# A change to a kernel

A Trainium2 kernel in raw Bass for eight cores. Each change is traced through the code before it is run; then its result is given, and at the end why.

## The inputs

From the reference program:

~~~python
D_MODEL = 1024
BATCH = 8
SEQ = 2048
DEPTH = 4
DEC_BATCH = 128
DEC_SEQ = 4
PAST_LEN = 16384
PAGE_SIZE = 128
N_AB = (DEPTH + 1) // 2
N_C = DEPTH // 2
D_POOL = D_MODEL // 2
POOL_WINDOWS = (2, 4, 8, 16)
N_POOL_GROUPS = len(POOL_WINDOWS)
POOL_GROUP = D_POOL // N_POOL_GROUPS
POOL_HIST = max(POOL_WINDOWS) - 1
D_GMLP = D_MODEL // 2
GMLP_CHUNK = 128
H_GMLP = 4
GMLP_HEAD = D_GMLP // H_GMLP
D_IN_AB = D_POOL + 2 * D_GMLP
D_MIX_AB = D_POOL + D_GMLP
D_CONV = D_MODEL
CONV_WIDTH = 31
CONV_HIST = CONV_WIDTH - 1
D_FF = 4 * D_MODEL
EPS = 1e-6
kernel_name = 'pool_gmlp_conformer_hybrid_step'
def setup_inputs(seed: int = 0) -> dict:
    key = jax.random.key(seed)
    ks = jax.random.split(key, 24)
    f32 = jnp.float32
    def nrm(k, shape, s):
        return s * jax.random.normal(k, shape, f32)
    return {
        'x_prompt': nrm(ks[0], (BATCH, SEQ, D_MODEL), 1.0),
        'x_sample': nrm(ks[1], (DEC_BATCH, DEC_SEQ, D_MODEL), 1.0),
        'state_pool': nrm(ks[2], (N_AB, DEC_BATCH, POOL_HIST, D_POOL), 1.0),
        'state_conv': nrm(ks[3], (N_C, DEC_BATCH, CONV_HIST, D_CONV), 0.5),
        'norm_mix': 1.0 + nrm(ks[4], (DEPTH, D_MODEL), 0.02),
        'norm_ffn': 1.0 + nrm(ks[5], (DEPTH, D_MODEL), 0.02),
        'norm_final': 1.0 + nrm(ks[6], (D_MODEL,), 0.02),
        'ab_w_in': nrm(ks[7], (N_AB, D_MODEL, D_IN_AB), D_MODEL ** -0.5),
        'ab_pool_w': nrm(ks[8], (N_AB, N_POOL_GROUPS, POOL_GROUP, POOL_GROUP), POOL_GROUP ** -0.5),
        'ab_pool_scale': 1.0 + nrm(ks[9], (N_AB, D_POOL), 0.02),
        'ab_ln_g': 1.0 + nrm(ks[10], (N_AB, D_GMLP), 0.02),
        'ab_ln_b': nrm(ks[11], (N_AB, D_GMLP), 0.02),
        'ab_ws': nrm(ks[12], (N_AB, H_GMLP, GMLP_CHUNK, GMLP_CHUNK), GMLP_CHUNK ** -0.5),
        'ab_bs': 1.0 + nrm(ks[13], (N_AB, H_GMLP, GMLP_CHUNK), 0.02),
        'ab_w_out': nrm(ks[14], (N_AB, D_MIX_AB, D_MODEL), D_MIX_AB ** -0.5),
        'c_w_pw1': nrm(ks[15], (N_C, D_MODEL, 2 * D_CONV), D_MODEL ** -0.5),
        'c_w_dw': nrm(ks[16], (N_C, CONV_WIDTH, D_CONV), CONV_WIDTH ** -0.5),
        'c_b_dw': nrm(ks[17], (N_C, D_CONV), 0.02),
        'c_ln_g': 1.0 + nrm(ks[18], (N_C, D_CONV), 0.02),
        'c_ln_b': nrm(ks[19], (N_C, D_CONV), 0.02),
        'c_w_pw2': nrm(ks[20], (N_C, D_CONV, D_MODEL), D_CONV ** -0.5),
        'ffn_w1': nrm(ks[21], (DEPTH, D_MODEL, D_FF), D_MODEL ** -0.5),
        'ffn_w2': nrm(ks[22], (DEPTH, D_FF, D_MODEL), D_FF ** -0.5),
    }
~~~

## The kernel

This version passes the check below. Parts that the changes do not touch are left out, as marked.

~~~python
import numpy as np
import concourse.bass as bass
import concourse.mybir as mybir
from concourse.bass_utils import run_bass_kernel_spmd
F32 = mybir.dt.float32
BF16 = mybir.dt.bfloat16
U8 = mybir.dt.uint8
AF = mybir.ActivationFunctionType
ALU = mybir.AluOpType
NCORES = 8
D = 1024
SEQ = 2048
NS = 64
NSEQ = 16
NTOK = SEQ + NS
DEPTH = 4
# ... lines 17 to 33 left out
PC_GLB = 248
# ... lines 35 to 41 left out
    def up(self, key, by=1):
        self.n += by
        self.points[key] = self.n
        return self.sem, by
    def at(self, key):
        return self.sem, self.points.get(key, 0) if self.points.get("counting") else self.points[key]
# ... lines 48 to 51 left out
    def wait_ge(self, sem, val):
        if val > self.seen.get(sem.name, 0):
            self.seen[sem.name] = val
            self.e.wait_ge(sem, val)
# ... lines 56 to 58 left out
        self.of = {}
        self.freed = {}
    def take(self, key, freed, b=None):
# ... lines 62 to 64 left out
        before = self.freed.get(b)
        self.freed[b] = freed
        self.of[key] = b
# ... lines 68 to 70 left out
        self.x0, self.n = x0, n
TILES = [Tile(512 * t, 512) for t in range(4)] + [Tile(SEQ, NS)]
def write_program(tables):
# ... lines 74 to 106 left out
    ncs_old = dout("ncs_old", [2, NSEQ, 26, D])
    ncs_new = dout("ncs_new", [2, 128, 8, NS])
    gv = dout("gv", [2, NS, 512])
    PE, ACT, DVE, POOL, SP = (Engine(e) for e in (nc.tensor, nc.scalar, nc.vector, nc.gpsimd, nc.sync))
# ... lines 111 to 117 stand in the diff
    d_hc, d_shs, d_gl, d_pw2, d_sos = (signal(n) for n in ("d_hc", "d_shs", "d_gl", "d_pw2", "d_sos"))
    d_wP = [signal("d_wP%d" % j) for j in range(2)]
    d_sh = [[signal("d_sh%d_%d" % (c, j)) for j in range(2)] for c in range(8)]
    d_ev = [signal("d_ev%d" % j) for j in range(NEV)]
    d_y = signal("d_y")
    ssum = signal("ssum")
    hacc, oacc = signal("hacc"), signal("oacc")
    vacc, aacc, uacc, macc, gacc, pacc, rsum = (signal(n) for n in ("vacc", "aacc", "uacc", "macc", "gacc", "pacc", "rsum"))
    sacc, cacc, conv, lsum, csum = (signal(n) for n in ("sacc", "cacc", "conv", "lsum", "csum"))
    squared, logged, rooted = signal("squared"), signal("logged"), signal("rooted")
    relued, vgelu, acopied, ugelu, vlog, vroot, pmixed = (
        signal(n) for n in ("relued", "vgelu", "acopied", "ugelu", "vlog", "vroot", "pmixed"))
    sigm, stgs, convw, convsq, meansq, silued, clog, croot = (
        signal(n) for n in ("sigm", "stgs", "convw", "convsq", "meansq", "silued", "clog", "croot"))
    warmed = signal("warmed")
    ready, added, normed, hid, xnew = (signal(n) for n in ("ready", "added", "normed", "hid", "xnew"))
    vstat, vnorm, pooledr, gpart, gated = (signal(n) for n in ("vstat", "vnorm", "pooledr", "gpart", "gated"))
# ... lines 135 to 138 left out
    X = sb("X", [128, 8, NTOK])
    A = sb("A", [128, 8 * NTOK], BF16)
    Av = A[:].rearrange("p (c t) -> p c t", t=NTOK)
    ring = sb("ring", [128, 4, PAGE], BF16)
    pcols = sb("pcols_sb", [128, PC_N])
    ones_b = sb("ones_b", [128, 128], BF16)
    mean_b = sb("mean_b", [128, 128], BF16)
    blk8 = sb("blk8_sb", [128, 16, 8], BF16)
    eps_t, warm = sb("eps_t", [128, 1]), sb("warm", [128, 1])
# ... lines 148 to 150 left out
    psum = nc.alloc_psum_tensor("psum", [128, 8, 512], F32)
    banks = Banks()
# ... lines 153 to 161 left out
    def rview(s, off, k, n):
        return ring[:, s, off:off + k * n].rearrange("p (k n) -> p k n", n=n)
    def pc(col):
        return pcols[:, col:col + 1]
    hids = [wview(20480 + 8192 * j, [8, 512], BF16) for j in range(2)]
    rbs = [wview(36864 + 2048 * j, [512], F32) for j in range(2)]
    Cst = wview(0, [4, 128], F32)
# ... lines 169 to 195 left out
    rs = [wview(16384 + 2048 * j, [512], F32) for j in range(2)]
# ... lines 197 to 200 left out
    VA, U, OUT = 1, 2, 3
# ... lines 202 to 207 left out
    PSS = 3
# ... lines 209 to 211 left out
        return 5 + 2 * (t % 2)
    AB_NORMS = {0: {0: [("a", 0, 1)], 1: [("a", 0, 2)], 2: [("a", 0, 3), ("a", 0, 4)], 3: [("f", 0, 0)], 4: [("f", 0, 1)]},
                2: {0: [("a", 2, 3)], 1: [("a", 2, 4)], 2: [("f", 2, 0)], 3: [("f", 2, 1)], 4: [("f", 2, 2)]}}
# ... lines 215 to 226 stand in the diff
                return "c", l + 1, ti - 2
        return None
    big_norms = [("a", 0, 0)]
    for l in range(DEPTH):
        if l % 2 == 0:
# ... lines 232 to 238 stand in the diff
    small_norms = [(k, l, 4) for l in range(DEPTH) for k in ("c" if l % 2 else "a", "f")] + [("y", 3, 4)]
    norm_before.update(zip(small_norms[1:], small_norms))
    def norm_dst(key):
        t = TILES[key[2]]
        if key[0] == "c":
            return hs[key[2] % 2] if key[2] < 4 else hs_s
        return Av[:, :, t.x0:t.x0 + t.n]
# ... lines 246 to 249 left out
    def x_ready(key, half=1):
        kind, l, t = key
        if kind == "f":
            return xnew.at(("p", l, t, 7))
# ... lines 254 to 260 stand in the diff
    def by8(ap):
        return ap.rearrange("p (q s) -> p q s", q=8)
    def smp(ap):
        return ap.rearrange("p (c t) -> p c t", t=NS)
# ... lines 265 to 267 left out
        for j in range(NEV):
            eng.wait_ge(*d_ev[j].at((l, max(b for b in range(blk + 1) if b % NEV == j))))
    def last_x(l, t):
# ... lines 271 to 278 stand in the diff
            if t == 1:
                SP.wait_ge(*d_w[VA][0].at((0, "va")))
# ... lines 281 to 299 stand in the diff
            SP.wait_ge(*d_st.at((l, "s")))
        for l in (1, 3):
            SP.wait_ge(*d_gl.at((l, "p")))
        SP.wait_ge(*d_old.at(3))
    def sp_ab_params(l):
# ... lines 305 to 307 left out
        for dst, src in ((Cst, bs_d[i].partition_broadcast(128)), (maskT, maskT_d), (bdmask, bdmask_d),
                         (invcnt, invcnt_d)):
            SP.e.dma_start(out=dst, in_=src).then_inc(*d_abp.up(l, 16))
    def sp_ab(l):
        i = l // 2
        SP.e.dma_start(out=nps_old[i], in_=sp_tm[i, :, 4:15, :]).then_inc(*d_old.up(l, 16))
        SP.wait_ge(*vnorm.at((l, 3, 3)))
        SP.e.dma_start(out=lng_bc, in_=lng_d[i].partition_broadcast(128)).then_inc(*d_lnbc.up(l, 16))
        SP.e.dma_start(out=lnb_bc, in_=lnb_d[i].partition_broadcast(128)).then_inc(*d_lnbc.up(l, 16))
# ... lines 317 to 327 left out
        SP.e.dma_start(out=nps_new[i].rearrange("(c p) t -> p c t", p=128), in_=a_cmp).then_inc(*d_st.up((l, "s"), 16))
        SP.wait_ge(*vnorm.at((l, 4, "gv")))
        SP.e.dma_start(out=gv[i], in_=vf[:NS, 0, :]).then_inc(*d_gv.up(l, 16))
    def sp_c(l):
        i = l // 2
        SP.e.dma_start(out=ncs_old[i], in_=sc_tm[i, :, 4:30, :]).then_inc(*d_old.up(l, 16))
        SP.wait_ge(*glu.at((l, 4, 7)))
        SP.e.dma_start(out=ncs_new[i], in_=gl).then_inc(*d_gl.up((l, "s"), 16))
# ... lines 336 to 364 left out
        POOL.e.dma_start(out=dst, in_=src).then_inc(*d_w[page][j].up(key, 16))
# ... lines 366 to 381 left out
    def load_out(l):
        load(OUT, 0, (l, "out"), rview(OUT, 0, 8, D), w_out_d[l // 2].rearrange("(kc p) n -> p kc n", p=128))
    def load_pw1(l, j):
        load(PW1[j], 0, (l, "pw1"), rview(PW1[j], 0, 8, D),
             w_pw1_d[l // 2].rearrange("(kc p) n -> p kc n", p=128)[:, :, j * D:(j + 1) * D])
# ... lines 387 to 396 stand in the diff
            (pool_ab if l % 2 == 0 else pool_c)(l)
            if l % 2 == 0:
                POOL.wait_ge(*aacc.at((l, 4, 3)))
# ... lines 400 to 403 left out
                POOL.wait_ge(*pacc.at(("p", l, 4, 7)))
# ... lines 405 to 436 left out
    def pool_ws(l):
        i = l // 2
        if l > 0:
            POOL.wait_ge(*csum.at(("p", l - 1, 4, 7)))
        POOL.e.dma_start(out=wmT, in_=wsT_d[i].rearrange("h s t -> s h t")).then_inc(*d_ws.up(l, 16))
        POOL.e.dma_start(out=wmTs, in_=wsTs_d[i].rearrange("h s t -> s h t")).then_inc(*d_ws.up(l, 16))
# ... lines 443 to 446 left out
        for T in range(5):
# ... lines 448 to 484 left out
        POOL.e.dma_start(out=wPs[c % 2], in_=wP_d[l // 2, :, 8 * c:8 * c + 8, :]).then_inc(*d_wP[c % 2].up((l, c), 16))
# ... lines 486 to 492 left out
        POOL.e.dma_start(out=gsP[:, :, 0:4, :], in_=scP[i]).then_inc(*d_hc.up(l, 16))
# ... lines 494 to 499 left out
        POOL.e.dma_start(out=pw2[:, 0:6, :], in_=pw2_v[:, 0:6, :]).then_inc(*d_pw2.up((l, 0), 16))
        for c in range(2, 8):
            POOL.wait_ge(*built.at((l, 8 * c - 9)))
            load_wP(l, c)
        conv_landed(POOL, l, NB - 1)
        POOL.e.dma_start(out=pw2[:, 6:8, :], in_=pw2_v[:, 6:8, :]).then_inc(*d_pw2.up((l, 1), 16))
# ... lines 506 to 512 stand in the diff
    def pe_take(key, sig, point, b=None):
        b, before = banks.take(key, (sig, point), b)
        if before:
            PE.wait_ge(*before[0].at(before[1]))
        return b
    def pe_norm(key):
        n = TILES[key[2]].n
# ... lines 520 to 525 stand in the diff
        return ins
    def pe_project(acc, key, w, ti):
        t = TILES[ti]
        for o in range(8):
            if ti < 4 or o == 0:
                b = pe_take(key + (o if ti < 4 else 7,), xnew, key + (o if ti < 4 else 7,))
            cols = psum[:, b, :] if ti < 4 else smp(psum[:, b, :])[:, o, :]
            ins = mm8(cols, lambda k: w[:, k, o * 128:(o + 1) * 128], lambda k: Av[:, k, t.x0:t.x0 + t.n])
            if ti < 4 or o == 7:
                ins.then_inc(*acc.up(key + (o,)))
    def pe_ffn(l):
        def hidden(q, ti):
            t, p, key = TILES[ti], w1_page(l, q), ffn_norm(l, q, ti)
            w1 = rview(p, 0, 8, 1024)
            for j in range(8):
                if key and ti < 4 and j == 7:
                    pe_norm(key)
                if l % 2 == 0 and q == 0 and ti == 0 and j == 4:
                    pe_ab_gate(l, 4)
                    pe_ab_mix(l, 4)
                if ti < 4 or j == 0:
                    b = pe_take(("h", l, q, ti, j if ti < 4 else 7), hid, (l, q, ti, j if ti < 4 else 7))
                if j % 4 == 0:
                    PE.wait_ge(*d_w[p][j // 4].at((l, "w1", q)))
                    PE.wait_ge(*normed.at(("f", l, ti, 7)))
                cols = psum[:, b, :] if ti < 4 else smp(psum[:, b, :])[:, j, :]
# ... lines 552 to 561 stand in the diff
                if key and o == 5:
                    pe_norm(key)
                point = ("o", l, q, ti, o if ti < 4 else 7)
                if ti < 4 or o == 0:
                    b = pe_take(point, xnew, point)
                cols = psum[:, b, :] if ti < 4 else smp(psum[:, b, :])[:, o, :]
# ... lines 568 to 586 stand in the diff
            if T < 4:
                b = pe_take(("g", l, T, hd), gpart, (l, T, hd))
                for k2 in range(4):
                    ins = PE.e.matmul(psum[:, b, 128 * k2:128 * k2 + 128], lhsT=zb[:, k2, hd * 128:(hd + 1) * 128],
                                      rhs=wmT[:, hd, :], start=(k2 == 0), stop=(k2 == 3), skip_group_check=True)
                ins.then_inc(*gacc.up((l, T, hd)))
                continue
            if hd == 0:
                b = pe_take(("g", l, 4, 3), gpart, (l, 4, 3))
            ins = PE.e.matmul(smp(psum[:, b, :])[:, hd, :], lhsT=zb[:NS, 0, hd * 128:(hd + 1) * 128], rhs=wmTs[:, hd, :],
                              start=(hd == 0), stop=(hd == 3), skip_group_check=True)
            if hd == 3:
                ins.then_inc(*gacc.up((l, 4, 3)))
    def pe_ab_mix(l, T):
        t, pw = TILES[T], rview(U, 4096, 4, 128)
        PE.wait_ge(*d_w[U][1].at((l, "u")))
        for g in range(4):
# ... lines 604 to 606 left out
            ins = PE.e.matmul(psum[:, b, :] if T < 4 else smp(psum[:, b, :])[:, g, :], lhsT=pw[:, g, :],
                              rhs=Av[:, g, t.x0:t.x0 + t.n], start=True, stop=True, skip_group_check=True)
            ins.then_inc(*macc.up((l, T, g)))
    def pe_ab(l):
        w_v, w_a, w_u = rview(VA, 0, 8, 512), rview(VA, 4096, 8, 512), rview(U, 0, 8, 512)
        def four(acc, name, freed, T, w, mix=False):
            t = TILES[T]
            for c in range(4):
                if mix and c == 2 and T < 4:
                    pe_ab_mix(l, T - 1)
                if T < 4:
                    b = pe_take((name, l, T, c), freed, (l, T, c))
                elif c == 0:
                    b = pe_take((name, l, 4, 3), freed, (l, "cmp") if freed is acopied else (l, 4, 3))
                cols = psum[:, b, :] if T < 4 else smp(psum[:, b, :])[:, c, :]
                ins = mm8(cols, lambda k: w[:, k, c * 128:(c + 1) * 128], lambda k: Av[:, k, t.x0:t.x0 + t.n])
                if T < 4 or c == 3:
# ... lines 624 to 662 stand in the diff
            t, h = TILES[ti], norm_dst(("c", l, ti))
            for c in range(8):
                if ti in C_NORM and c == 5:
                    pe_norm(("c", l, C_NORM[ti]))
# ... lines 667 to 677 left out
                ins = mm8(o2, lambda k: w_s[:, k, c * 128:(c + 1) * 128], lambda k: h[:, k, :])
                if ti < 4 or c == 7:
                    ins.then_inc(*sacc.up((l, ti, c)))
                ins = mm8(o1, lambda k: w_c[:, k, c * 128:(c + 1) * 128], lambda k: h[:, k, :])
                if ti < 4 or c == 7:
                    ins.then_inc(*cacc.up((l, ti, c)))
        def sums(c, pair):
            for t in pair:
# ... lines 686 to 689 left out
                PE.e.matmul(psum[:, ps_mean(t), :], lhsT=mean_b[:], rhs=cvb[t % 2], start=(c == 0), stop=(c == 7),
                            skip_group_check=True)
                PE.wait_ge(*convsq.at((l, t, c)))
                PE.e.matmul(psum[:, ps_sq(t), :], lhsT=mean_b[:], rhs=sqb[t % 2], start=(c == 0), stop=(c == 7),
                            skip_group_check=True).then_inc(*lsum.up((l, t, c)))
# ... lines 695 to 697 left out
        for blk in range(NB):
# ... lines 699 to 711 left out
            for d in range(ND):
                ins = PE.e.matmul(psum[:, PSS, 16 * (blk % 32):16 * (blk % 32) + 16], lhsT=dg[:, d, :],
# ... lines 714 to 719 left out
        def group(t, o, b=None):
            b = pe_take(("p", l, t, o), xnew, ("p", l, t, o), b)
            for k in range(8):
# ... lines 723 to 725 left out
                ins = PE.e.matmul(psum[:, b, :], lhsT=pw2[:, k, o * 128:(o + 1) * 128],
# ... lines 727 to 733 left out
        banks.n = 0
        for o in range(8):
            if o == 4:
# ... lines 737 to 739 left out
                for x, src in ((0, cvb_s), (1, sqb_s)):
                    for c in range(8):
                        ins = PE.e.matmul(psum[:, b, NS * x:NS * x + NS], lhsT=mean_b[:], rhs=src[:, c, :], start=(c == 0),
                                          stop=(c == 7), skip_group_check=True)
                ins.then_inc(*lsum.up((l, "s")))
# ... lines 745 to 748 left out
            group(3, o)
        PE.wait_ge(*silued.at((l, 4, 7)))
        pe_project(csum, ("p", l, 4), pw2, 4)
# ... lines 752 to 759 stand in the diff
            act_ffn(l)
    def act_squares(key, half):
        t = TILES[key[2]]
        lo, hi = (4 * half, 4 * half + 4) if t.n == 512 else (0, 8)
        if half and t.n < 512:
            return
        ACT.wait_ge(*x_ready(key, half))
        if key[0] == "c" and key[2] < 2:
            ACT.wait_ge(*d_st.at((key[1] - 1, "s")))
        ACT.e.activation(out=norm_dst(key)[:, lo:hi, :], in_=X[:, lo:hi, t.x0:t.x0 + t.n], func=AF.Square
                         ).then_inc(*squared.up(key + (hi,)))
    def act_log(key):
        n = TILES[key[2]].n
        ACT.wait_ge(*ssum.at(key))
        if key in norm_before:
            ACT.wait_ge(*normed.at(norm_before[key] + (7,)))
        ACT.e.activation(out=norm_rt(key)[:, :n], in_=psum[:, banks.of[("n",) + key], :n], func=AF.Ln, scale=1.0 / D,
                         bias=eps_t[:, 0:1]).then_inc(*logged.up(key))
    def act_exp(key):
        ACT.wait_ge(*logged.at(key))
        ACT.e.activation(out=norm_rt(key), in_=norm_rt(key), func=AF.Exp, scale=-0.5).then_inc(*rooted.up(key))
    def act_root(key):
# ... lines 782 to 788 stand in the diff
            if n == 0 and l % 2 == 0:
                ACT.wait_ge(*gated.at((l, 3, 3)))
            if n >= 2:
                ACT.wait_ge(*hid.at((l,) + evictions[n - 2]))
            ACT.e.activation(out=rbs[n % 2], in_=psum[:, banks.of["h", l, q, ti, j], :], func=AF.Relu
                             ).then_inc(*relued.up((l, q, ti, j)))
# ... lines 795 to 798 left out
            if key:
                if j == 0 or ti == 4:
                    act_squares(key, 0)
                if j == 1 or ti == 4:
                    act_squares(key, 1)
# ... lines 804 to 814 stand in the diff
            ACT.wait_ge(*macc.at((l, T, g)))
            ps = psum[:, banks.of["m", l, T, g], :] if T < 4 else smp(psum[:, banks.of["m", l, 4, 3], :])[:, g, :]
            ACT.e.activation(out=Av[:, g, t.x0:t.x0 + t.n], in_=ps, func=AF.Identity, scale=pc(PC_PSCALE + l // 2 * 4 + g)
                             ).then_inc(*pmixed.up((l, T, g)))
    def act_ab(l):
        ACT.wait_ge(*d_const.at("pcols"))
        def gelu_u(T):
            for c in range(4) if T < 4 else [3]:
                ACT.wait_ge(*uacc.at((l, T, c)))
                if T == 4:
                    ACT.wait_ge(*gacc.at((l, 3, 3)))
                elif T:
                    ACT.wait_ge(*gated.at((l, T - 1, c)))
                if T < 4:
                    out, ps = u[:, c, :], psum[:, banks.of["u", l, T, c], :]
                else:
                    out, ps = u_s, smp(psum[:, banks.of["u", l, 4, 3], :])[:, 0:4, :]
                ACT.e.activation(out=out, in_=ps, func=AF.Gelu).then_inc(*ugelu.up((l, T, c)))
# ... lines 833 to 839 stand in the diff
            for k2 in range(ns):
                ACT.wait_ge(*vacc.at((l, T, k2)))
                if T:
                    ACT.wait_ge(*vnorm.at((l, T - 1, k2)))
                ACT.e.activation(out=vf[:m, k2, :], in_=psum[:m, banks.of["v", l, T, k2], :], func=AF.Gelu
                                 ).then_inc(*vgelu.up((l, T, k2)))
            if T == 4:
                act_ab_mix(l, 3)
                gelu_u(4)
                ACT.wait_ge(*aacc.at((l, 4, 3)))
                ACT.wait_ge(*d_hist.at(l))
                ps = smp(psum[:, banks.of["a", l, 4, 3], :])[:, 0:4, :]
                ACT.e.activation(out=as_ext[:, :, :, 15:19], in_=ps.rearrange("p c (s j) -> p c s j", j=4), func=AF.Copy
                                 ).then_inc(*acopied.up((l, 4)))
                ACT.e.activation(out=a_cmp, in_=ps, func=AF.Copy).then_inc(*acopied.up((l, "cmp")))
            else:
                for c in range(4):
                    if T and c == 2:
                        act_ab_mix(l, T - 1)
                    ACT.wait_ge(*aacc.at((l, T, c)))
                    if T:
                        ACT.wait_ge(*pooledr.at((l, T - 1, c)))
# ... lines 862 to 876 stand in the diff
            else:
                act_squares(keys[0], 0)
                act_squares(keys[0], 1)
    def act_c(l):
        i = l // 2
        n = 0
        for ti in MIXT:
# ... lines 884 to 928 left out
        def roots(tiles):
            for t in tiles:
                ACT.wait_ge(*cstat.at((l, t)))
                ACT.e.activation(out=rs[t % 2], in_=rs[t % 2], func=AF.Ln, bias=eps_t[:, 0:1]).then_inc(*clog.up((l, t)))
            for t in tiles:
                ACT.wait_ge(*clog.at((l, t)))
                ACT.e.activation(out=rs[t % 2], in_=rs[t % 2], func=AF.Exp, scale=-0.5).then_inc(*croot.up((l, t)))
        def silu(t, c):
            ACT.wait_ge(*cnorm.at((l, t, c // 2)))
            ACT.e.activation(out=by8(Av[:, c, 512 * t:512 * t + 512]), in_=cv(c, t), func=AF.Silu,
                             scale=pc(PC_CLG + 8 * i + c), bias=pc(PC_CLB + 8 * i + c)).then_inc(*silued.up((l, t, c)))
        def preload(func, key):
# ... lines 941 to 947 stand in the diff
        roots((1,))
        preload(AF.Silu, [(l, "silu"), (l, "ln")])
        for c in range(8):
# ... lines 951 to 974 left out
        for c in range(8):
            ACT.wait_ge(*cnorm.at((l, "s")))
            ACT.e.activation(out=Av[:, c, SEQ:NTOK], in_=Ds[:, c, :], func=AF.Silu,
                             scale=pc(PC_CLG + 8 * i + c), bias=pc(PC_CLB + 8 * i + c)).then_inc(*silued.up((l, 4, c)))
        act_squares(("f", l, 1), 0)
        act_squares(("f", l, 1), 1)
    def dve_program():
# ... lines 982 to 988 stand in the diff
        dve_ws(0)
        for l in range(DEPTH):
            (dve_ab if l % 2 == 0 else dve_c)(l)
            dve_ffn(l)
    def dve_ws(l):
        DVE.wait_ge(*d_abp.at(l))
        DVE.wait_ge(*d_ws.at(l))
        DVE.e.tensor_tensor(out=wmT, in0=wmT, in1=maskT.unsqueeze(1).to_broadcast([128, 4, 128]), op=ALU.mult
                            ).then_inc(*ready.up(("wmT", l)))
        DVE.e.tensor_tensor(out=wmTs, in0=wmTs, in1=bdmask.unsqueeze(1).to_broadcast([64, 4, 64]), op=ALU.mult
                            ).then_inc(*ready.up(("ws", l)))
    def dve_add_chunks(key):
        sq = norm_dst(key)
        DVE.wait_ge(*squared.at(key + (8,)))
        for w in (4, 2, 1):
            if w < 4:
                DVE.wait_ge(*added.at(key + (2 * w,)))
            DVE.e.tensor_tensor(out=sq[:, 0:w, :], in0=sq[:, 0:w, :], in1=sq[:, w:2 * w, :], op=ALU.add
                                ).then_inc(*added.up(key + (w,) if w > 1 else key))
    def dve_apply(key, c):
        t = TILES[key[2]]
        out, x, r = norm_dst(key)[:, c, :], X[:, c, t.x0:t.x0 + t.n], norm_rt(key)
        if key[0] == "y":
            out = x
        DVE.wait_ge(*rooted.at(key))
        DVE.e.scalar_tensor_tensor(out=out, in0=x, scalar=pc(norm_gain(key) + c), in1=r, op0=ALU.mult, op1=ALU.mult
                                   ).then_inc(*normed.up(key + (c,)))
    def dve_add(sig, key, ti):
        t, o = TILES[ti], key[-1]
        DVE.wait_ge(*sig.at(key))
        ps = psum[:, banks.of[key], :]
        if ti < 4:
            x = X[:, o, t.x0:t.x0 + t.n]
        else:
            x, ps = X[:, :, t.x0:t.x0 + t.n], smp(ps)
        if sig is csum:
            q = 8 if ti < 4 else 4
            x = x.rearrange("p (s q) -> p s q", q=q) if ti < 4 else x.rearrange("p c (s q) -> p c s q", q=q)
# ... lines 1027 to 1033 stand in the diff
                DVE.wait_ge(*xnew.at(("o", l, q - 1, ti, 7)))
            for o in range(8) if ti < 4 else [7]:
# ... lines 1036 to 1077 stand in the diff
        i, t = l // 2, TILES[T]
        for hd in range(4):
            DVE.wait_ge(*gacc.at((l, T, hd if T < 4 else 3)))
            DVE.wait_ge(*ready.at(("cst", l)))
            if T < 4:
                ps, cst, out = psum[:, banks.of["g", l, T, hd], :].rearrange("p (k t) -> p k t", t=128), Cst[:, hd, :], tmp
                cst, out = cst.unsqueeze(1).to_broadcast([128, 4, 128]), tmp.rearrange("p (k t) -> p k t", t=128)
                to, uu = tmp, u[:, hd, :]
            else:
                ps = smp(psum[:, banks.of["g", l, 4, 3], :])[:, hd, :].rearrange("p (s j) -> p s j", j=4)
                cst = Cst[:, hd, 0:4].unsqueeze(1).to_broadcast([128, NSEQ, 4])
# ... lines 1089 to 1122 left out
                                    ).then_inc(*pooledr.up((l, 0, g)))
    def dve_ab(l):
        i = l // 2
# ... lines 1126 to 1132 stand in the diff
                DVE.wait_ge(*vgelu.at((l, T, k2)))
                if T:
                    DVE.wait_ge(*vnorm.at((l, T - 1, 3)))
                DVE.e.bn_stats(st6[:m, k2, :], vf[:m, k2, :]).then_inc(*vstat.up((l, T, "six", k2)))
                DVE.wait_ge(*vstat.at((l, T, "six", k2)))
                DVE.e.bn_aggr(mv[:m, k2, :], st6[:m, k2, :]).then_inc(*vstat.up((l, T, k2)))
            DVE.wait_ge(*vstat.at((l, T, ns - 1)))
            DVE.wait_ge(*vroot.at((l, T)))
            for k2 in range(ns):
                if T:
# ... lines 1143 to 1148 stand in the diff
                                           op0=ALU.subtract, op1=ALU.mult).then_inc(*vnorm.up((l, 4, "g")))
                DVE.wait_ge(*vnorm.at((l, 4, "g")))
                DVE.e.scalar_tensor_tensor(out=vf[:m, 0, :], in0=vf[:m, 0, :], scalar=vr[:m, 0:1], in1=lnb_bc[:m, :],
                                           op0=ALU.mult, op1=ALU.add).then_inc(*vnorm.up((l, 4, "gv")))
                dve_add_chunks(keys[0])
            if T and l:
                DVE.wait_ge(*xnew.at(last_x(l, T - 1)))
            for o in range(8):
                if T < 4:
                    for key in keys:
                        dve_apply(key, o)
# ... lines 1160 to 1172 stand in the diff
        i = l // 2
        DVE.wait_ge(*oacc.at(("o", l - 1, 3, 4, 7)))
        n = 0
        for ti in MIXT:
# ... lines 1177 to 1251 left out
        def add(t, o):
# ... lines 1253 to 1291 left out
        DVE.e.tensor_tensor(out=rs_s, in0=psum[:, b, NS:2 * NS], in1=rs_s, op=ALU.subtract
                            ).then_inc(*cstat.up((l, "s", "var")))
        DVE.e.tensor_tensor(out=Ds, in0=Ds, in1=psum[:, b, 0:NS].unsqueeze(1).to_broadcast([128, 8, NS]), op=ALU.subtract
                            ).then_inc(*cstat.up((l, "s", "sub")))
        DVE.wait_ge(*croot.at((l, "s")))
        DVE.wait_ge(*cstat.at((l, "s", "sub")))
        DVE.e.tensor_tensor(out=Ds, in0=Ds, in1=rs_s.unsqueeze(1).to_broadcast([128, 8, NS]), op=ALU.mult
                            ).then_inc(*cnorm.up((l, "s")))
# ... lines 1300 to 1331 left out
def kernel(x_prompt, x_sample, state_pool, state_conv, norm_mix, norm_ffn, norm_final,
# ... lines 1333 to 1385 left out
    def smp(old, new, width):
        outs = []
        for c in range(NCORES):
            o = R[c][old]
            nw = np.transpose(R[c][new], (0, 2, 1)).reshape(2, NSEQ, 4, width)
            outs.append(np.concatenate([o, nw], axis=2))
        return np.concatenate(outs, axis=1)
# ... lines 1393 to 1400 left out
~~~

## The check

Each version is built for the chip and then run in the instruction-level simulator with its race detector on. The run must end, and the outputs must be finite and agree with the reference within bounds. A version can fail by a data race, a semaphore race, a deadlock, NaN or inf, wrong values, a read of memory that it has not written, or a refusal by the build. The simulator fills memory that was never written with NaN and refuses most reads of bytes that still belong to an earlier tile.

## Change 1, to the kernel above

~~~diff
--- before.py
+++ after.py
@@ -111,7 +111,7 @@
     def signal(name):
         return Signal(nc, name, tables.setdefault(name, {"counting": True}))
     d_const, d_blk = signal("d_const"), signal("d_blk")
-    d_x = [signal("d_x%d" % i) for i in range(6)]
+    d_x = [signal("d_x%d" % i) for i in range(8)]
     d_abp, d_ws, d_hist, d_st, d_gv, d_old = (signal(n) for n in ("d_abp", "d_ws", "d_hist", "d_st", "d_gv", "d_old"))
     d_lnbc = signal("d_lnbc")
     d_w = [[signal("d_w%d_%d" % (s, j)) for j in range(2)] for s in range(4)]
@@ -215,12 +215,14 @@
     C_NORM = {0: 4, 1: 2, 2: 3}
     def late_norm(l):
         return AB_NORMS[l][4][0] if l % 2 == 0 else ("f", l, 1)
+    def steps(l):
+        return [(q, ti) for q in range(4) for ti in ((0, 1, 2, 4, 3) if (l, q) == (DEPTH - 1, 3) else range(5))]
     def ffn_norm(l, q, ti):
         if q == 0 and 1 <= ti <= 3 and (l != 2 or ti > 1):
             return "f", l, ti + 1
         if q == 3 and ti >= 2:
             if l == DEPTH - 1:
-                return "y", l, ti - 2
+                return "y", l, (0, 2, 1)[ti - 2]
             if l % 2:
                 return "a", l + 1, ti - 2
             if ti < 4:
@@ -232,7 +234,7 @@
             big_norms += [k for st in range(5) for k in AB_NORMS[l][st]]
         else:
             big_norms += [("c", l, 2), ("c", l, 3), ("f", l, 0), ("f", l, 1)]
-        big_norms += [ffn_norm(l, q, ti) for q in range(4) for ti in range(5) if ffn_norm(l, q, ti)]
+        big_norms += [ffn_norm(l, q, ti) for q, ti in steps(l) if ffn_norm(l, q, ti)]
     big_norms += [("y", 3, 3)]
     big_norms = [k for k in big_norms if k[2] < 4]
     norm_before = dict(zip(big_norms[1:], big_norms))
@@ -254,7 +256,7 @@
         if kind == "y":
             return xnew.at(last_x(DEPTH, t))
         if l == 0:
-            return d_x[half if t == 0 else t + 1].at("x")
+            return d_x[t + 3].at("x")
         return xnew.at(last_x(l, t))
     def oct_(ap):
         return ap.rearrange("p (s q) -> p q s", q=8)
@@ -271,8 +273,8 @@
         return ("o", l - 1, 3, t, 7)
     def sp_program():
         xv = xT.rearrange("(c p) t -> p c t", p=128)
-        for h in range(2):
-            SP.e.dma_start(out=X[:, 4 * h:4 * h + 4, 0:512], in_=xv[:, 4 * h:4 * h + 4, 0:512]).then_inc(*d_x[h].up("x", 16))
+        for h in range(4):
+            SP.e.dma_start(out=X[:, 2 * h:2 * h + 2, 0:512], in_=xv[:, 2 * h:2 * h + 2, 0:512]).then_inc(*d_x[h].up("x", 16))
         SP.e.dma_start(out=pcols[:], in_=pcols_d).then_inc(*d_const.up("pcols", 16))
         sp_ab_params(0)
         for t in (1, 2, 3, 4):
@@ -281,19 +283,20 @@
             if t == 2:
                 SP.wait_ge(*d_w[U][0].at((0, "u")))
             x0, n = TILES[t].x0, TILES[t].n
-            SP.e.dma_start(out=X[:, :, x0:x0 + n], in_=xv[:, :, x0:x0 + n]).then_inc(*d_x[t + 1].up("x", 16))
+            SP.e.dma_start(out=X[:, :, x0:x0 + n], in_=xv[:, :, x0:x0 + n]).then_inc(*d_x[t + 3].up("x", 16))
         for l in range(DEPTH):
             (sp_ab if l % 2 == 0 else sp_c)(l)
             if l == 1:
                 sp_ab_params(2)
         yv = yT.rearrange("(c p) t -> p c t", p=128)
-        for t in range(5):
+        for t in (0, 1, 2, 4, 3):
             x0, n = TILES[t].x0, TILES[t].n
-            for h in range(2):
-                SP.wait_ge(*normed.at(("y", 3, t, 4 * h + 3)))
-                SP.e.dma_start(out=yv[:, 4 * h:4 * h + 4, x0:x0 + n], in_=X[:, 4 * h:4 * h + 4, x0:x0 + n]
+            w = 2 if t == 3 else 4
+            for h in range(8 // w):
+                SP.wait_ge(*normed.at(("y", 3, t, w * h + w - 1)))
+                SP.e.dma_start(out=yv[:, w * h:w * h + w, x0:x0 + n], in_=X[:, w * h:w * h + w, x0:x0 + n]
                                ).then_inc(*d_y.up((t, h), 16))
-        SP.wait_ge(*d_y.at((4, 1)))
+        SP.wait_ge(*d_y.at((3, 3)))
         for l in (0, 2):
             SP.wait_ge(*d_gv.at(l))
             SP.wait_ge(*d_st.at((l, "p")))
@@ -387,10 +390,12 @@
     def pool_program():
         POOL.wait_ge(*d_x[0].at("x"))
         load_va(0, 0)
+        pool_ws(0)
         load_va(0, 1)
         load_u(0)
-        pool_ws(0)
+        POOL.wait_ge(*d_x[4].at("x"))
         load_out(0)
+        POOL.wait_ge(*d_x[5].at("x"))
         load_w1(0, 0)
         POOL.e.dma_start(out=blk8[:], in_=blk8_d.rearrange("p (c r) -> p c r", r=8)).then_inc(*d_blk.up("blk", 16))
         for l in range(DEPTH):
@@ -506,7 +511,9 @@
     def pe_program():
         PE.wait_ge(*ready.at("ones"))
         PE.wait_ge(*ready.at("mean"))
-        pe_norm(("a", 0, 0))
+        b = pe_take(("n", "a", 0, 0), logged, ("a", 0, 0))
+        for k in range(8):
+            pe_square_sum(("a", 0, 0), b, k, k | 1)
         for l in range(DEPTH):
             (pe_ab if l % 2 == 0 else pe_c)(l)
             pe_ffn(l)
@@ -520,6 +527,12 @@
         b = pe_take(("n",) + key, logged, key)
         PE.wait_ge(*added.at(key))
         PE.e.matmul(psum[:, b, :n], lhsT=ones_b[:], rhs=norm_dst(key)[:, 0, :], start=True, stop=True).then_inc(*ssum.up(key))
+    def pe_square_sum(key, b, k, made):
+        PE.wait_ge(*squared.at(key + ("chunk", made)))
+        ins = PE.e.matmul(psum[:, b, :], lhsT=ones_b[:], rhs=norm_dst(key)[:, k, :], start=(k == 0), stop=(k == 7),
+                          skip_group_check=True)
+        if k == 7:
+            ins.then_inc(*ssum.up(key))
     def mm8(out, lhs, rhs):
         for k in range(8):
             ins = PE.e.matmul(out, lhsT=lhs(k), rhs=rhs(k), start=(k == 0), stop=(k == 7), skip_group_check=True)
@@ -552,10 +565,14 @@
                 ins = mm8(cols, lambda k: w1[:, k, j * 128:(j + 1) * 128], lambda k: Av[:, k, t.x0:t.x0 + t.n])
                 if ti < 4 or j == 7:
                     ins.then_inc(*hacc.up((l, q, ti, j)))
-        def outer(q, ti, key=None):
+        def outer(n, key=None):
+            q, ti = seq[n]
             t, p = TILES[ti], w2_page(l, q)
             w2 = rview(p, 0, 8, 1024)
-            hb = hids[(5 * q + ti) % 2]
+            hb = hids[n % 2]
+            last = (l, q, ti) == (DEPTH - 1, 3, 3)
+            if last:
+                nb = pe_take(("n", "y", l, 3), logged, ("y", l, 3))
             PE.wait_ge(*d_w[p][0].at((l, "w2", q)))
             PE.wait_ge(*hid.at((l, q, ti, 7)))
             for o in range(8):
@@ -568,19 +585,21 @@
                 ins = mm8(cols, lambda k: w2[:, k, o * 128:(o + 1) * 128], lambda k: hb[:, k, :t.n])
                 if ti < 4 or o == 7:
                     ins.then_inc(*oacc.up(point))
-        for q in range(4):
-            for ti in range(5):
-                hidden(q, ti)
-                if q == 0 and ti == 0 and l % 2 == 0:
-                    PE.wait_ge(*gated.at((l, 4, 3)))
-                    PE.wait_ge(*pmixed.at((l, 4, 3)))
-                    pe_project(pacc, ("p", l, 4), rview(OUT, 0, 8, D), 4)
-                if q or ti:
-                    outer(q if ti else q - 1, ti - 1 if ti else 4, ffn_norm(l, q, ti) if ti == 4 else None)
-        outer(3, 4)
-        if l == DEPTH - 1:
-            pe_norm(("y", l, 3))
-            pe_norm(("y", l, 4))
+                if last and o > 1:
+                    pe_square_sum(("y", l, 3), nb, o - 2, o - 2)
+            if last:
+                for k in (6, 7):
+                    pe_square_sum(("y", l, 3), nb, k, k)
+        seq = steps(l)
+        for n, (q, ti) in enumerate(seq):
+            hidden(q, ti)
+            if n == 0 and l % 2 == 0:
+                PE.wait_ge(*gated.at((l, 4, 3)))
+                PE.wait_ge(*pmixed.at((l, 4, 3)))
+                pe_project(pacc, ("p", l, 4), rview(OUT, 0, 8, D), 4)
+            if n:
+                outer(n - 1, ffn_norm(l, q, ti) if ti == 4 else None)
+        outer(19, ("y", l, 4) if l == DEPTH - 1 else None)
     def pe_ab_gate(l, T):
         PE.wait_ge(*vnorm.at((l, T, 3 if T < 4 else "z")))
         for hd in range(4):
@@ -624,39 +643,48 @@
                     ins.then_inc(*acc.up((l, T, c)))
             if mix and T == 4:
                 pe_ab_mix(l, 3)
-        def proj(ti, key=None):
+        def proj(ti, keys=()):
             PE.wait_ge(*d_w[OUT][0].at((l, "out")))
             PE.wait_ge(*gated.at((l, ti, 3)))
             PE.wait_ge(*pmixed.at((l, ti, 3)))
             pe_project(pacc, ("p", l, ti), rview(OUT, 0, 8, D), ti)
-            if key:
+            for key in keys:
                 pe_norm(key)
         for T in range(5):
             t = TILES[T]
-            PE.wait_ge(*normed.at(("a", l, T, 7)))
             PE.wait_ge(*d_w[VA][0].at((l, "va")))
             m = min(t.n, 128)
-            for k2 in range(t.n // 128 or 1):
-                b = pe_take(("v", l, T, k2), vgelu, (l, T, k2))
-                mm8(psum[:m, b, :], lambda k: Av[:, k, t.x0 + k2 * 128:t.x0 + k2 * 128 + m],
-                    lambda k: w_v[:, k, :]).then_inc(*vacc.up((l, T, k2)))
-            PE.wait_ge(*d_w[VA][1].at((l, "va")))
-            four(aacc, "a", acopied, T, w_a, T > 0)
-            if T < 4:
-                for key in AB_NORMS[l][T]:
-                    pe_norm(key)
-                if T:
-                    proj(T - 1)
-            PE.wait_ge(*d_w[U][0].at((l, "u")))
-            four(uacc, "u", ugelu, T, w_u)
+            parts = range(t.n // 128 or 1)
+            vb = [pe_take(("v", l, T, k2), vgelu, (l, T, k2)) for k2 in parts]
+            for k in range(8):
+                PE.wait_ge(*normed.at(("a", l, T, k)))
+                for k2 in parts:
+                    ins = PE.e.matmul(psum[:m, vb[k2], :], lhsT=Av[:, k, t.x0 + k2 * 128:t.x0 + k2 * 128 + m],
+                                      rhs=w_v[:, k, :], start=(k == 0), stop=(k == 7), skip_group_check=True)
+                    if k == 7:
+                        ins.then_inc(*vacc.up((l, T, k2)))
             if T == 0:
                 PE.wait_ge(*ready.at(("ws", l)))
                 b = pe_take(("rs", l), ready, ("cst", l))
                 PE.e.matmul(psum[:, b, :], lhsT=ones_b[:], rhs=wmT.rearrange("p h t -> p (h t)"), start=True, stop=True
                             ).then_inc(*rsum.up(l))
+            if T == 1 and l == 0:
+                pe_ab_gate(0, 0)
+            PE.wait_ge(*d_w[VA][1].at((l, "va")))
+            four(aacc, "a", acopied, T, w_a, T > 0)
             if T < 4:
+                if l or T > 1:
+                    for key in AB_NORMS[l][T]:
+                        pe_norm(key)
+                if T:
+                    proj(T - 1, AB_NORMS[l][T] if (l, T) == (0, 1) else ())
+            PE.wait_ge(*d_w[U][0].at((l, "u")))
+            four(uacc, "u", ugelu, T, w_u)
+            if l == 0 and T == 0:
+                pe_norm(AB_NORMS[0][0][0])
+            elif T < 4:
                 pe_ab_gate(l, T)
-        proj(3, AB_NORMS[l][4][0])
+        proj(3, AB_NORMS[l][4])
     def pe_c(l):
         w_c, w_s = rview(PW1[0], 0, 8, D), rview(PW1[1], 0, 8, D)
         for ti in MIXT:
@@ -752,8 +780,11 @@
         pe_norm(("f", l, 1))
     def act_program():
         ACT.wait_ge(*ready.at("eps"))
-        act_squares(("a", 0, 0), 0)
-        act_squares(("a", 0, 0), 1)
+        ACT.e.activation(out=warm[:], in_=eps_t[:], func=AF.Square).then_inc(*warmed.up("start"))
+        for h in range(4):
+            ACT.wait_ge(*d_x[h].at("x"))
+            ACT.e.activation(out=norm_dst(("a", 0, 0))[:, 2 * h:2 * h + 2, :], in_=X[:, 2 * h:2 * h + 2, 0:512], func=AF.Square
+                             ).then_inc(*squared.up(("a", 0, 0, "chunk", 2 * h + 1)))
         act_root(("a", 0, 0))
         for l in range(DEPTH):
             (act_ab if l % 2 == 0 else act_c)(l)
@@ -782,7 +813,7 @@
         act_log(key)
         act_exp(key)
     def act_ffn(l):
-        evictions = [(q, ti, j) for q in range(4) for ti in range(5) for j in (range(8) if ti < 4 else [7])]
+        evictions = [(q, ti, j) for q, ti in steps(l) for j in (range(8) if ti < 4 else [7])]
         for n, (q, ti, j) in enumerate(evictions):
             key = ffn_norm(l, q, ti)
             ACT.wait_ge(*hacc.at((l, q, ti, j)))
@@ -804,11 +835,14 @@
                 if j == 7:
                     act_root(key)
         if l == DEPTH - 1:
-            for t in (3, 4):
-                act_squares(("y", l, t), 0)
-                act_squares(("y", l, t), 1)
-            for t in (3, 4):
-                act_root(("y", l, t))
+            act_squares(("y", l, 4), 0)
+            for c in range(8):
+                ACT.wait_ge(*xnew.at(("o", l, 3, 3, c)))
+                ACT.e.activation(out=norm_dst(("y", l, 3))[:, c, :], in_=X[:, c, TILES[3].x0:SEQ], func=AF.Square
+                                 ).then_inc(*squared.up(("y", l, 3, "chunk", c)))
+                if c == 6:
+                    act_root(("y", l, 4))
+            act_root(("y", l, 3))
     def act_ab_mix(l, T):
         t = TILES[T]
         for g in range(4):
@@ -833,7 +867,8 @@
         for T in range(5):
             t, keys = TILES[T], AB_NORMS[l][T]
             m, ns = min(t.n, 128), t.n // 128 or 1
-            if T < 4:
+            late = l == 0 and T < 2
+            if T < 4 and not late:
                 for key in keys:
                     act_squares(key, 0)
                     act_squares(key, 1)
@@ -862,15 +897,26 @@
                         ACT.wait_ge(*halo.at((l, T)))
                     ACT.e.activation(out=a_ext[:, c, 15:527], in_=psum[:, banks.of["a", l, T, c], :], func=AF.Copy
                                      ).then_inc(*acopied.up((l, T, c)))
+            if l == 0 and T == 1:
+                for key in keys:
+                    act_squares(key, 0)
+                    act_squares(key, 1)
             ACT.wait_ge(*vstat.at((l, T, ns - 1)))
             ACT.e.activation(out=vr[:m, 0:ns], in_=mv[:m, 0:ns, 1], func=AF.Ln, bias=eps_t[:m, 0:1]
                              ).then_inc(*vlog.up((l, T)))
-            if T < 4:
+            if T < 4 and not late:
                 for key in keys:
                     act_log(key)
             ACT.wait_ge(*vlog.at((l, T)))
             ACT.e.activation(out=vr[:m, 0:ns], in_=vr[:m, 0:ns], func=AF.Exp, scale=-0.5).then_inc(*vroot.up((l, T)))
-            if T < 4:
+            if late:
+                for key in keys:
+                    if T == 0:
+                        act_squares(key, 0)
+                        act_squares(key, 1)
+                    act_root(key)
+                gelu_u(T)
+            elif T < 4:
                 for key in keys:
                     act_exp(key)
                 gelu_u(T)
@@ -941,7 +987,7 @@
             if len(key) > 1:
                 ACT.wait_ge(*warmed.at(key[1]))
             ACT.e.activation(out=warm[:], in_=eps_t[:], func=func).then_inc(*warmed.up(key[0]))
-        preload(AF.Ln, [(l, "ln")] + ([(l - 2, "silu")] if l > 1 else []))
+        preload(AF.Ln, [(l, "ln")] + [(l - 2, "silu") if l > 1 else "start"])
         mean_square(0)
         roots((0,))
         mean_square(1)
@@ -982,7 +1028,6 @@
         DVE.e.memset(ones_b[:], 1.0).then_inc(*ready.up("ones"))
         DVE.e.memset(mean_b[:], 1.0 / D).then_inc(*ready.up("mean"))
         DVE.e.memset(eps_t[:], EPS).then_inc(*ready.up("eps"))
-        dve_add_chunks(("a", 0, 0))
         DVE.wait_ge(*d_const.at("pcols"))
         for c in range(8):
             dve_apply(("a", 0, 0), c)
@@ -1027,7 +1072,8 @@
             ps = ps.rearrange("p (q s) -> p s q", q=q) if ti < 4 else ps.rearrange("p c (q s) -> p c s q", q=q)
         DVE.e.tensor_tensor(out=x, in0=ps, in1=x, op=ALU.add).then_inc(*xnew.up(key))
     def dve_ffn(l):
-        def outer(q, ti, key=None):
+        def outer(s, key=None):
+            q, ti = seq[s]
             if q == 0:
                 DVE.wait_ge(*xnew.at(("p", l, ti, 7)))
             else:
@@ -1036,42 +1082,41 @@
                 if key:
                     dve_apply(key, o)
                 dve_add(oacc, ("o", l, q, ti, o), ti)
-        n = 0
-        for q in range(4):
-            for ti in range(5):
-                t, key = TILES[ti], ffn_norm(l, q, ti)
-                hb = hids[(5 * q + ti) % 2]
-                for j in range(8) if ti < 4 else [7]:
-                    DVE.wait_ge(*relued.at((l, q, ti, j)))
-                    if q or ti > 1:
-                        m = 5 * q + ti - 2
-                        DVE.wait_ge(*oacc.at(("o", l, m // 5, m % 5, 7)))
-                    DVE.e.tensor_tensor(out=hb[:, j, :] if ti < 4 else hb[:, :, :NS],
-                                        in0=psum[:, banks.of["h", l, q, ti, j], :] if ti < 4 else smp(psum[:, banks.of["h", l, q, ti, j], :]),
-                                        in1=rbs[n % 2] if ti < 4 else smp(rbs[n % 2]), op=ALU.mult).then_inc(*hid.up((l, q, ti, j)))
-                    n += 1
-                    if q == 0 and ti == 0:
-                        dve_apply(late_norm(l), j)
-                        if j == 5 and l % 2 == 0:
-                            dve_ab_gate(l, 4)
-                    if key and j == 4:
-                        dve_add_chunks(key)
-                if key and ti == 4:
+        n, seq = 0, steps(l)
+        for s, (q, ti) in enumerate(seq):
+            t, key = TILES[ti], ffn_norm(l, q, ti)
+            hb = hids[s % 2]
+            for j in range(8) if ti < 4 else [7]:
+                DVE.wait_ge(*relued.at((l, q, ti, j)))
+                if s > 1:
+                    DVE.wait_ge(*oacc.at(("o", l) + seq[s - 2] + (7,)))
+                DVE.e.tensor_tensor(out=hb[:, j, :] if ti < 4 else hb[:, :, :NS],
+                                    in0=psum[:, banks.of["h", l, q, ti, j], :] if ti < 4 else smp(psum[:, banks.of["h", l, q, ti, j], :]),
+                                    in1=rbs[n % 2] if ti < 4 else smp(rbs[n % 2]), op=ALU.mult).then_inc(*hid.up((l, q, ti, j)))
+                n += 1
+                if q == 0 and ti == 0:
+                    dve_apply(late_norm(l), j)
+                    if j == 5 and l % 2 == 0:
+                        dve_ab_gate(l, 4)
+                if key and j == 4:
                     dve_add_chunks(key)
-                if q == 0 and ti == 0 and l % 2 == 0:
-                    dve_add(pacc, ("p", l, 4, 7), 4)
-                if q or ti:
-                    outer(q if ti else q - 1, ti - 1 if ti else 4, key if ti < 4 else None)
-                if key and ti == 4:
-                    for c in range(8):
-                        dve_apply(key, c)
-                if q == 1 and ti == 0 and l == 1:
-                    dve_ws(2)
-        outer(3, 4)
+            if key and ti == 4:
+                dve_add_chunks(key)
+            if q == 0 and ti == 0 and l % 2 == 0:
+                dve_add(pacc, ("p", l, 4, 7), 4)
+            beside = key and ti < 4 and s and seq[s - 1][1] < 4
+            if s:
+                outer(s - 1, key if beside else None)
+            if key and not beside:
+                for c in range(8):
+                    dve_apply(key, c)
+            if q == 1 and ti == 0 and l == 1:
+                dve_ws(2)
         if l == DEPTH - 1:
-            for t in (3, 4):
-                dve_add_chunks(("y", l, t))
-            for t in (3, 4):
+            dve_add_chunks(("y", l, 4))
+        outer(19)
+        if l == DEPTH - 1:
+            for t in (4, 3):
                 for c in range(8):
                     dve_apply(("y", l, t), c)
     def dve_ab_gate(l, T):
@@ -1126,7 +1171,14 @@
         for T in range(5):
             t, keys = TILES[T], AB_NORMS[l][T]
             m, ns = min(t.n, 128), t.n // 128 or 1
-            if T < 4:
+            if T == 0:
+                DVE.wait_ge(*rsum.at(l))
+                DVE.wait_ge(*d_abp.at(l))
+                for hd in range(4):
+                    DVE.e.scalar_tensor_tensor(out=Cst[:, hd, :], in0=psum[:, banks.of["rs", l], 128 * hd:128 * hd + 128],
+                                               scalar=pc(PC_GLB + 4 * i + hd), in1=Cst[:, hd, :], op0=ALU.mult, op1=ALU.add
+                                               ).then_inc(*ready.up(("cst", l, hd) if hd < 3 else ("cst", l)))
+            if T < 4 and (l or T):
                 for key in keys:
                     dve_add_chunks(key)
             for k2 in range(ns):
@@ -1143,6 +1195,8 @@
                     DVE.wait_ge(*gacc.at((l, T - 1, 3)))
                 DVE.e.tensor_scalar(out=zb[:m, k2, :], in0=vf[:m, k2, :], scalar1=mv[:m, k2, 0:1], scalar2=vr[:m, k2:k2 + 1],
                                     op0=ALU.subtract, op1=ALU.mult).then_inc(*vnorm.up((l, T, k2) if T < 4 else (l, T, "z")))
+            if l == 0 and T == 0:
+                dve_add_chunks(keys[0])
             if T == 4:
                 DVE.wait_ge(*d_lnbc.at(l))
                 DVE.e.scalar_tensor_tensor(out=vf[:m, 0, :], in0=vf[:m, 0, :], scalar=mv[:m, 0, 0:1], in1=lng_bc[:m, :],
@@ -1160,13 +1214,6 @@
                 if T:
                     dve_add(pacc, ("p", l, T - 1, o), T - 1)
             dve_ab_pooled(l, T)
-            if T == 0:
-                DVE.wait_ge(*rsum.at(l))
-                DVE.wait_ge(*d_abp.at(l))
-                for hd in range(4):
-                    DVE.e.scalar_tensor_tensor(out=Cst[:, hd, :], in0=psum[:, banks.of["rs", l], 128 * hd:128 * hd + 128],
-                                               scalar=pc(PC_GLB + 4 * i + hd), in1=Cst[:, hd, :], op0=ALU.mult, op1=ALU.add
-                                               ).then_inc(*ready.up(("cst", l, hd) if hd < 3 else ("cst", l)))
             if T < 4:
                 dve_ab_gate(l, T)
     def dve_c(l):
~~~

### Trace

1. Inventory, in diff order.
   - `d_x` grows from 6 to 8 semaphores. Tile 0 of X loads as four 2-chunk DMAs; tiles 1 to 4 use `d_x[t + 3]`.
   - `steps(l)` swaps tiles 3 and 4 in the last quarter of the last layer; `ffn_norm` and `big_norms` follow it.
   - The y stores are reordered, tile 3 in four pieces.
   - POOL: `pool_ws(0)` moves earlier, and waits on `d_x[4]` and `d_x[5]` are added.
   - PE: the first norm becomes eight accumulating `pe_square_sum` matmuls. `pe_ffn` walks `seq`, and the last outer keeps a norm bank `nb` open.
   - `pe_ab`: v runs k-outer over four banks, gate(0,0) moves into T = 1, and for l = 0 the norms of T = 0 and T = 1 move later. `proj` takes a list of keys.
   - ACT: chunked squares at both ends, and `late` handling in `act_ab`.
   - DVE: `dve_ffn` walks `seq`, `Cst` is computed at the head of T = 0, and the `dve_add_chunks` calls move.

2. Do the loads start? SP issues tile 0 on `d_x[0..3]`, each to 16. Tile 1 waits for `d_w[VA][0]`, which POOL issues first, after `d_x[0]`. Tile 2 waits for `d_w[U][0]`, issued by `load_u(0)` before POOL reaches `POOL.wait_ge(*d_x[4].at("x"))`. Tile 2's index is 2 + 3 = 5, so the second POOL wait is met too. No cycle appears among these waits. `x_ready` for l = 0 gives 4 to 7 for t = 1 to 4, matching SP.

3. First norm. ACT squares chunk pairs 0-1, 2-3, 4-5, 6-7 under points 1, 3, 5, 7; PE asks for `k | 1`, which is 1, 1, 3, 3, 5, 5, 7, 7. `start` is set at k = 0 only, and the Trainium skill's PSUM page says such a matmul clears the written-bits and the following ones accumulate. `ssum` rises at k = 7. The removed DVE chunk add leaves no reader of `added` for that key among the printed lines. This part holds.

4. Tile T = 0, l = 0. PE takes four v banks, then the `rs` bank, then four a banks, four u banks and one norm bank.
   - `rs` is freed by `ready ("cst", 0)`. DVE now makes that at the head of T = 0, after `rsum` and `d_abp`, so it depends on nothing later.
   - ACT does vf, the a copies, `vr`, the squares of ("a",0,1), then `act_root`, which needs `ssum`. PE gives `ssum` after the u matmuls.
   - Does that norm need `gelu_u(0)`, which sits behind `act_root` on ACT? At that moment only the four u banks wait on ACT's gelu. The a banks are freed by copies already made, so rotation over the eight banks of `psum` lets the norm through; the lines that choose a bank are left out.
   - DVE adds the chunks after the `zb` writes, which follow `vroot`; ACT issues the squares right after `vroot`. This stage moves on.

5. Tile T = 1, first half. PE waits `normed ("a",0,1,k)`, does v, then `pe_ab_gate(0, 0)`. Its input `vnorm (0,0,3)` was made in T = 0, and DVE frees its banks through `gpart`. DVE then enters T = 1 and stops in `dve_add_chunks(("a",0,2))` until ACT squares it. ACT first needs `vacc`, `aacc` and the T = 0 mix. These rest on pooled and gate results DVE finished in T = 0; the halo lines are left out. The squares follow, DVE goes on through `bn_stats`, and ACT reaches `vroot`.

6. Tile T = 1, second half: can ACT's `act_root(("a",0,2))` be served? It needs `ssum ("a",0,2)`. PE no longer makes that norm before the projection, since `if l or T > 1` is false. It calls `proj(T - 1, AB_NORMS[l][T] if (l, T) == (0, 1) else ())`, which runs all of `pe_project(pacc, ("p", 0, 0), ...)` and only then `pe_norm(("a",0,2))`.
   - For ti = 0, each o of 0 to 7 takes a full bank, freed by `xnew ("p",0,0,o)`. That is eight banks, all of `psum[128, 8, 512]`. The norm is a ninth take.
   - `xnew ("p",0,0,o)` comes from DVE's T = 1 loop. For each o it first runs `dve_apply(key, o)` with key ("a",0,2), and then, under `if T:`, `dve_add(pacc, ("p", l, T - 1, o), T - 1)`.
   - `dve_apply` begins `DVE.wait_ge(*rooted.at(key))`. So the very first add, o = 0, stands behind `rooted ("a",0,2)`.

7. Closing the chain: DVE's o = 0 add waits for `rooted`, ACT's `act_exp` waits for `logged`, and `act_log` waits for `ssum`. PE raises `ssum` only in `pe_norm`, after eight projection takes and a ninth of its own. `pe_take` always waits for the bank's previous holder. Before any add, no projection bank is free.

8. Does the unseen choice of bank in `Banks.take` matter? With eight rotating banks the norm lands on o = 0's bank and waits for its add. With a bank set apart for norms, only seven remain and o = 7 waits for an earlier add. Nine full-bank claims in eight banks always force a wait on some `xnew ("p",0,0,o)` before `ssum`. No choice breaks the cycle, and no other engine makes that `xnew`. Before the change the norm stood ahead of `proj`, so `rooted` did not depend on it.

9. The end of the kernel. `nb` is taken before the eight outputs and stays open until `pe_square_sum` k = 7, after o = 7, with `pe_norm(("y",3,4))` at o = 5 as one more take. Under plain rotation by eight, o = 6 would come back to `nb` and wait for `logged ("y",3,3)`, which needs the later k = 7. That one depends on the left-out bank choice. The store points for tile 3, w = 2, are 1, 3, 5, 7 and the final wait (3, 3) exists.

10. The other FFN changes. `hids[s % 2]` is reused after `oacc` of `seq[s - 2]`, which matches PE's `hids[n % 2]`. With `beside`, norms whose predecessor step is tile 4 are applied after the adds. Nothing fails here.

11. Weighing: the T = 1 cycle among PE, ACT and DVE in the first layer is met on every schedule and comes long before the end-of-kernel question. No earlier race was found. The forecast is a deadlock.

Verdict before the run: it deadlocks (chance of passing: 4 in 100).

### Result

The version deadlocked.

~~~text
DeadlockException: Deadlock detected!
simulate(): machine quiescent with 5 timeline(s) still parked — deadlock:
  Core 0: ACT waits for PE, PE waits for DVE, DVE waits for ACT.
  Core 0: ACT is stuck at I-17757 (EventSemaphore, just before kernel.py:807): ssum (Sem156) is 2 and must be >= 3. PE I-362 (Matmult, kernel.py:529) would add 1, but comes 2 instructions after I-360, where PE is stuck; 42 more instructions would add to it.
  Core 0: PE is stuck at I-360 (EventSemaphore, just before kernel.py:529): xnew (Sem194) is 0 and must be >= 1. DVE I-20984 (TensorTensor, kernel.py:1073) would add 1, but comes 3 instructions after I-20981, where DVE is stuck; 659 more instructions would add to it.
  Core 0: DVE is stuck at I-20981 (EventSemaphore, just before kernel.py:1059): rooted (Sem173) is 2 and must be >= 3. ACT I-17761 (Activation, kernel.py:811) would add 1, but comes 4 instructions after I-17757, where ACT is stuck; 42 more instructions would add to it.
  Core 0: SP is stuck at I-25960 (EventSemaphore, just before kernel.py:318): vnorm (Sem196) is 8 and must be >= 16. DVE I-21074 (TensorScalarPtr, kernel.py:1196) would add 1, but comes 93 instructions after I-20981, where DVE is stuck; 29 more instructions would add to it.
  Core 0: PL is stuck at I-25509 (EventSemaphore, just before kernel.py:478): acopied (Sem176) is 8 and must be >= 9. ACT I-17794 (Activation, kernel.py:898) would add 1, but comes 37 instructions after I-17757, where ACT is stuck; 27 more instructions would add to it.
~~~

## Trying a fix

Steps 6 to 8 found it. ACT's `ssum` 2 of 3 is ("a",0,2); PE's `xnew` 0 of 1 is ("p",0,0,0), awaited by that norm's bank; DVE's `rooted` 2 of 3 stops `dve_apply`. The norm is put back before the projection. Step 9's likely `nb` reuse at o = 6 is mended too.

~~~diff
--- before.py
+++ after.py
@@ -581,5 +581,5 @@
                 point = ("o", l, q, ti, o if ti < 4 else 7)
                 if ti < 4 or o == 0:
-                    b = pe_take(point, xnew, point)
+                    b = pe_take(point, xnew, point, banks.of["o", l, q, ti, o - 6] if last and o > 5 else None)
                 cols = psum[:, b, :] if ti < 4 else smp(psum[:, b, :])[:, o, :]
                 ins = mm8(cols, lambda k: w2[:, k, o * 128:(o + 1) * 128], lambda k: hb[:, k, :t.n])
@@ -674,9 +674,9 @@
             four(aacc, "a", acopied, T, w_a, T > 0)
             if T < 4:
-                if l or T > 1:
+                if l or T:
                     for key in AB_NORMS[l][T]:
                         pe_norm(key)
                 if T:
-                    proj(T - 1, AB_NORMS[l][T] if (l, T) == (0, 1) else ())
+                    proj(T - 1)
             PE.wait_ge(*d_w[U][0].at((l, "u")))
             four(uacc, "u", ugelu, T, w_u)
~~~

ACT squares ("a",0,2) after the T = 1 copies and DVE adds them before `bn_stats`, so `ssum` and `rooted` no longer need any projection add. The late squares stay. At the end, o = 6 and 7 take the banks of o = 0 and 1, whose `xnew` does not depend on `nb`. The remaining risk is a left-out line of `Banks.take` treating a given bank differently, or a race that the deadlock hid. A pass is likely. Chance of passing: 85 in 100.

The patched version passed the check.

The pass confirms that both edits together leave no deadlock, race or wrong value; it was not run on a chip. The T = 1 edit cures the cycle, but gives up the change's placement of ("a",0,2) after the projection; the late squares stay. DVE's loop, adding before `dve_apply`, may be another place to mend. The end edit rests on a guess at `Banks.take`, and no run tested it alone.

## Why change 1 failed

The rule comes from the code: waits that need each other never end. In the earlier kernel the same apply-before-add stood on DVE, but `pe_norm` preceded `proj`, so `rooted` never depended on those adds. A chip would hang as well; the Trainium skill's page on debugging hangs lists unsatisfiable semaphore waits as a cause.

The trace in hindsight. The forecast was right, decided by steps 6 to 8: nine claims on eight banks, with each add behind `rooted`.

Step 7 has two false phrases. "PE raises `ssum` only in `pe_norm`": `pe_square_sum` raises it too at k = 7; for ("a",0,2) it is `pe_norm`. "`pe_take` always waits": it waits under `if before:`, though all eight banks were held by then.

Steps 4 and 9 rested on the left-out `Banks.take`; step 8 rightly argued that no choice of bank breaks the cycle, and the wait on the o = 0 add fits plain rotation by eight.

Step 9's second fault was never reached by a run. Under that rotation nb, o = 0 to 4, the norm and o = 5 make eight takes, so o = 6 would return to nb before k = 4 to 7 are summed. The patched version rules this out by giving o = 6 and 7 the banks of o = 0 and 1.

To carry over. When a norm's matmul is moved behind other work that takes banks, count the takes up to and including its own. Where they outnumber the free banks, check that what frees the banks still needed does not sit, on its own engine, behind a wait for that norm.
